# A change to a kernel

A Trainium2 kernel in raw Bass. Each change is traced through the code before it is run; then its result is given, and at the end why.

## The inputs

From the reference program:

~~~python
D_MODEL = 1024
BATCH = 1
SEQ = 256
DEPTH = 2
MEM_LEN = 256
GRID_W = 64
CHUNK = 128
Q_BLOCK = 128
EPS = 1e-6
GM_GROUPS = 4
GM_GROUP_DIM = 128
GM_WIDTH = GM_GROUPS * GM_GROUP_DIM
HEAD_DIM = 64
N_Q_HEADS = 8
N_KV_HEADS = 2
Q_PER_KV = N_Q_HEADS // N_KV_HEADS
ATT_WIDTH = N_Q_HEADS * HEAD_DIM
KV_WIDTH = N_KV_HEADS * HEAD_DIM
ROPE_THETA = 10000.0
MIX_WIDTH = GM_WIDTH + ATT_WIDTH
IN_WIDTH = 2 * GM_WIDTH + ATT_WIDTH + 2 * KV_WIDTH
SPLITS = (GM_WIDTH, 2 * GM_WIDTH, 2 * GM_WIDTH + ATT_WIDTH, 2 * GM_WIDTH + ATT_WIDTH + KV_WIDTH)
X_HEADS = 4
X_HEAD_DIM = D_MODEL // X_HEADS
N_EXPERTS = 16
EC_FACTOR = 2
EXPERT_FF = 1024
RWKV_HEADS = 8
RWKV_HEAD_DIM = 64
RWKV_DIM = RWKV_HEADS * RWKV_HEAD_DIM
DECAY_LORA = 64
ICLR_LORA = 64
GATE_LORA = 128
LNX_EPS = 64e-5
MLA_HEADS = 8
QK_NOPE_DIM = 64
QK_ROPE_DIM = 32
V_HEAD_DIM = 64
Q_LORA_RANK = 256
KV_LORA_RANK = 128
NEG_INF = -1e30
FFN_DIM = 2816
CONV_WIDTH = 3
NORM_EPS = 1e-6
MAX_POS_OFFSET = 1024
def setup_inputs(seed=0):
    out = dict(first_inputs(seed))
    for name, value in second_inputs(seed + 1).items():
        if name != "x":
            out[name + "_2"] = value
    return out
def setup_inputs(seed=0):
    import zlib
    import numpy as np
    out = dict(_drawn_inputs(seed))
    spreads = {}
    factors = {'xattn_norm_g': 4.088,
     'attn_norm_2': 2.767,
     'iclr_base_2': 2.971,
     'lnx_w_2': 6.483,
     'lnx_b_2': 6.608,
     'q_norm_2': 8.0,
     'kv_norm_2': 7.12,
     'conv_b_2': 3.676,
     'final_norm_2': 7.883,
     'ffn_norm_2': 2.969}
    for name, (base, spread) in spreads.items():
        noise = np.random.default_rng([zlib.crc32(name.encode()), seed]).standard_normal(out[name].shape)
        drawn = base * np.exp(spread * noise) if base else spread * noise
        out[name] = jnp.asarray(drawn.astype(out[name].dtype))
    for name, factor in factors.items():
        out[name] = (out[name] * factor).astype(out[name].dtype)
    return out
~~~

## The kernel

This version passes the check below. Parts that the changes do not touch are left out, as marked.

~~~python
import math
import numpy as np
import concourse.bass as bass
from concourse import mybir
from concourse.alu_op_type import AluOpType as ALU
F32 = mybir.dt.float32
F32R = mybir.dt.float32r
I32 = mybir.dt.int32
ACT = mybir.ActivationFunctionType
AX = mybir.AxisListType
P = 128
D = 1024
KD = D // P
T = 256
NT = T // P
L = 2
# ... lines 17 to 22 left out
E, CAP, FF = 16, 32, 1024
# ... lines 24 to 39 left out
SLAB = 4096
# ... lines 41 to 54 left out
GATE_SLOTS = 2
EXPERT_SLABS = [E - 1 if s < GATE_SLOTS else E for s in range(SLOTS)]
# ... lines 57 to 67 left out
    at = 0
# ... lines 69 to 77 left out
def constants():
    c = np.zeros((P, NCONST), np.float32)
    def put(name, value):
        at, width = CONST_COLS[name]
# ... lines 82 to 92 left out
    put("iota_slot", np.broadcast_to(i % CAP + 1, (P, P)))
# ... lines 94 to 113 left out
    cols, at = {}, 0
# ... lines 115 to 118 left out
PAR1, SOON1 = _layout((("mix_g", 8), ("x_g", 8), ("ffn_g", 8), ("branch_g", 8), ("b_s", GM_G), ("router", KD * E)))
PAR2, SOON2 = _layout((("attn_g", 8), ("ffn_g", 8), ("mu", 14), ("decay_base", 4), ("iclr_base", 4), ("k_k", 4),
# ... lines 121 to 131 left out
def expert_rows(v):
    v = np.reshape(v, (L, 2, P, KD // 2, -1))
    return v.transpose(0, 2, 1, 3, 4).reshape(L, P, -1)
# ... lines 135 to 137 left out
def lay_out(a):
    soon1 = np.concatenate([
        columns(a["mix_norm_g"]), columns(a["xattn_norm_g"]), expert_rows(a["ffn_norm_g"]),
        columns(np.reshape(a["branch_norm_g"], (L, 2 * GM_W))), np.swapaxes(a["gm_b_s"], 1, 2),
        expert_rows(a["w_router"])], axis=2)
    late1 = np.concatenate([
        np.asarray(a["gm_w_s"]).transpose(0, 3, 1, 2).reshape(L, P, GM_G * P),
        rows(a["gm_v_norm_g"]), rows(a["q_norm_g"]), rows(a["k_norm_g"])], axis=2)
    soon2 = np.concatenate([
        columns(a["attn_norm_2"]), columns(a["ffn_norm_2"]), columns(a["mu_shift_2"]), columns(a["decay_base_2"]),
        columns(a["iclr_base_2"]), columns(a["k_k_2"]), columns(a["k_a_2"]), columns(np.reshape(a["r_k_2"], (L, RW))),
        columns(a["lnx_w_2"]), columns(a["lnx_b_2"]), columns(a["q_norm_2"]), columns(a["kv_norm_2"]),
        columns(np.reshape(a["conv_w_2"], (L, 3 * FFN))), columns(a["conv_b_2"])], axis=2)
    late2 = np.concatenate([
        np.concatenate([a["w_decay_up_2"], a["w_iclr_up_2"]], axis=1), np.asarray(a["w_gate_up_2"])], axis=2)
    soon = np.zeros((2 * L + 1, P, SOON), np.float32)
    soon[0:L, :, 0:SOON1], soon[L:2 * L, :, 0:SOON2] = soon1, soon2
# ... lines 155 to 159 left out
AREA = 18432
# ... lines 161 to 174 left out
group("first_gate", first=[("first_gate_loaded", 16 * GATE_SLOTS)])
# ... lines 176 to 214 left out
group("res_pe", first=[("out1_full", 4), ("out2_full", 4)], second=[("out3_full", 4), ("down_full", 4)])
group("x_act", first=[("x_routed_a", 2)])
group("x_dve", first=[("x_routed_d", 2)])
group("res_dve", first=[("x_mixed", 4), ("x_attended", 4)],
      mid=[("x_first", 2)], second=[("h_mixed", 4), ("h_ffn", 4)], post=[("y_final", 2)])
group("mem_pe", first=[("xq_full", 4), ("xv0_full", 2), ("xs_full", 2), ("xv1_full", 2), ("xpT_full", 4), ("xo_full", 4)])
# ... lines 221 to 230 left out
for n in ("onehot", "gated", "tok_full", "pick_T", "gu_full", "gu_T", "tok_cols", "hid_cols", "pick", "gu_rows", "gate_silu",
          "dn_rows_a", "dn_rows_d"):
    group(n, first=[(n, E)])
group("dn_full", first=[("dn_full", 2 * E)])
# ... lines 235 to 258 left out
class Signals:
    def __init__(self, nc, ctx):
        self.of = {}
        for name, phases in GROUPS.items():
            sem = ctx.enter_context(nc.semaphore(name))
            base = 0
            for i, phase in enumerate(phases):
                per, at = sum(n for _, n in phase), 0
                for signal, n in phase:
                    assert signal not in self.of, signal
                    self.of[signal] = (sem, base, per, at, n)
                    at += n
                base += per * (L if i in (1, 3) else 1)
    def __call__(self, signal):
        return self.of[signal][0]
    def at(self, signal, l, k=None):
        sem, base, per, at, n = self.of[signal]
        k = n if k is None else k
        return sem, l * per + (base + at) + k
    def prev(self, signal, l):
        sem, base, per, at, n = self.of[signal]
        assert at + n == per and base > 0
        return sem, l * per + base
# ... lines 282 to 284 left out
def allocate(nc, ctx):
# ... lines 286 to 289 left out
    m.ring = sb("ring", SLOTS, SLAB)
    m.x = sb("x", NT, D)
    m.xn = sb("xn", NT, D)
    hT_at = -(-nc.sbuf_base // 32) * 32
    m.hT = sb("hT", KD, T)
    m.con = sb("con", NCONST)
    m.par = sb("par", NPAR)
    m.soon = sb("soon", SOON)
    m.gains = sb("gains", 2 * KD)
    m.mem_g, m.first_g = m.gains[:, 0:KD], m.gains[:, KD:]
    m.factors = sb("factors", T)
    m.stat = sb("stat", 256)
    m.cs2 = sb("cs2", 2, NT, PE_D // 2)
    area_at = -(-nc.sbuf_base // 32) * 32
    m.area = sb("area", AREA)
    m.pos_i = sb("pos_i", NT, dt=I32)
    m.ps = ctx.enter_context(nc.psum_tensor("ps", [P, 8, BANK], F32))
    m.landed = [ctx.enter_context(nc.semaphore(f"slab_landed{s}")) for s in range(SLOTS)]
    m.free = [ctx.enter_context(nc.semaphore(f"slab_free{s}")) for s in range(SLOTS)]
    m.s = Signals(nc, ctx)
    m.at, m.prev = m.s.at, m.s.prev
    def const(name):
        at, width = CONST_COLS[name]
        return m.con[:, at:at + width]
    m.const = const
    m.ident = const("ident")
    def par(cols, name):
        at, width = cols[name]
        return m.par[:, at:at + width]
    m.par1 = lambda name: par(PAR1, name)
    m.par2 = lambda name: par(PAR2, name)
    used = [0]
    def view(*shape, at=None):
        n = int(np.prod(shape))
        if at is not None:
            used[0] = at
        a = m.area[:, used[0]:used[0] + n]
        used[0] += n
        assert used[0] <= AREA, used[0]
        if len(shape) == 1:
            return a
        names = "abcd"[:len(shape)]
        return a.rearrange(f"p ({' '.join(names)}) -> p {' '.join(names)}", **dict(zip(names[1:], shape[1:])))
    m.memT = view(KD, T, at=0)
    base = used[0]
    m.ug, m.vg = view(NT, GM_W), view(NT, GM_W)
    m.raw = view(NT, 768)
    m.rot, m.kd = view(NT, HEADS_QK, HD), view(NT, NKV, 2, HD)
    m.tmp = view(2, NT * HEADS_QK * HD // 2)
    m.qT, m.kT = view(NQ // 2, T), view(NKV, T)
    m.p, m.pT = view(NQ, T), view(NQ, 2, P)
    m.merged = view(NT, 2 * GM_W)
    m.xkT = view(KD, T, at=16384)
# ... lines 343 to 355 stand in the diff
    m.wa, m.gg = view(T), view(T)
    m.lat = view(NT, LAT)
    after_lat = used[0]
    m.KK, m.A, m.LW, m.C, m.E1 = (view(PAIRS, T) for _ in range(5))
    m.y = m.KK
    flat = m.xn[:, :, :].rearrange("p t d -> p (t d)")
    m.sq, m.rs = (flat[:, i * D:(i + 1) * D].rearrange("p (a b) -> p a b", b=T) for i in (0, 1))
    m.btok, m.ktok, m.vtok = (view(PAIRS, T, at=9536 + i * PAIRS * T) for i in range(3))
    m.Arb, m.Ark = view(UNITS, P, at=12608), view(UNITS, P, at=14656)
    assert used[0] == 16704
    names = ("X", "D", "ID", "DT")
    m.mat = {n: flat[:, i * BANK:(i + 1) * BANK].rearrange("p (u s) -> p u s", s=CH) for i, n in enumerate(names)}
    m.mat["Aak"] = view(UNITS, CH, at=16704)
    m.mat["D2"], m.mat["D2T"] = view(UNITS, CH, at=after_lat + 4 * PAIRS * T), view(UNITS, CH)
    m.rb, m.WU = view(UNITS, P, at=after_lat + PAIRS * T), flat.rearrange("p (u n) -> p u n", n=P)
    m.G, m.H = view(PAIRS, NCH, HD, at=after_lat + PAIRS * T), view(PAIRS, NCH, HD, at=14656)
    m.S = view(NCH - 2, PAIRS, HD, at=9536)
    m.QT = m.C
    m.ends = view(PAIRS, NCH, at=3072)
    m.lat_junk = flat[:, D:]
    m.yaT = m.V
    m.qm, m.km, m.vm = view(NT, MH + 1, QKD, at=11584), view(NT, MH, QKD), view(NT, RW)
    m.latT = view(3, T, at=16704)
    m.pe_tmp = view(4, NT * (MH + 1) * PE_D // 2, at=9536)
    m.qmT = view(MH, T, at=after_lat + 5 * PAIRS * T)
    m.kmT = m.xn[:, :, :].rearrange("p t (h b) -> p (t h) b", b=T)
    m.pm = (view(MH, P, at=after_lat + 2 * PAIRS * T), m.hT[:, :, :])
    m.pmT = m.xn[:, :, :].rearrange("p t (h k b) -> p (t h) k b", k=2, b=P)
    m.o2T = m.K
    m.sg = m.ring[:, SG_SLOT].rearrange("p (t n) -> p t n", t=NT)
    m.m1 = view(2, BANK, at=after_lat + PAIRS * T)
    m.diag1, m.diag2 = view(NT, P, at=11584), view(NT, P, at=2 * NF * T)
    m.rope_tmp = view(2, NT * PE_D // 2, at=16384)
    m.cb = view(2, 2, T, at=2 * NF * T)
    def over(name, base, at, *shape):
        return nc.alloc_sbuf_tensor_at(name, [P, *shape], F32R, offset=base + 4 * at)
    m.act_hi, m.act_lo = over("act_hi", area_at, 0, NF, T), over("act_lo", area_at, NF * T, NF, T)
    m.hi = over("slab_hi", area_at, 12288, 2, SLAB // 2)
    m.hT_hi1 = over("hT_hi1", area_at, 10240, KD, T)
    m.hT_hi = over("hT_hi", area_at, 16384, KD, T)
    m.n1_hi = over("n1_hi", area_at, after_lat + 5 * PAIRS * T, KD, T)
    m.n1_lo = over("n1_lo", area_at, 16384, KD, T)
    m.ident_r, m.causal_r = over("ident_r", area_at, 0, P), over("causal_r", area_at, P, P)
    m.hT_lo = over("hT_lo", hT_at, 0, KD, T)
    m.ring_lo = over("ring_lo", ring_at, 0, SLOTS, SLAB)
    m.fin1 = view(D, at=7168)
    m.fin2 = m.hT[:, 0:4, :].rearrange("p k n -> p (k n)")
    return m
def slab(m, slot, k, n):
    return m.ring[:, slot, 0:k * n].rearrange("p (k n) -> p k n", n=n)
# ... lines 406 to 409 left out
def act_high_columns(m, act, dst, gain, full, base, done, banks=range(4)):
    for b in banks:
        act.wait_ge(full, base + b + 1)
# ... lines 413 to 415 left out
def dve_low_columns(m, dve, lo, hi, gain, high_done, base, done, banks=range(4)):
    for b in banks:
        dve.wait_ge(high_done, base + 2 * b + 2)
# ... lines 419 to 423 left out
        ins = m.nc.tensor.matmul(out, lhs[a], rhs[b], start=start and i == 0, stop=stop and i == 2)
# ... lines 425 to 442 left out
def act_columns(m, act, dst, gain, full, base, done):
    for b in (0, 1):
        act.wait_ge(full, base + b + 1)
# ... lines 446 to 448 left out
def dve_columns(m, dve, dst, gain, full, base, done):
    for b in (2, 3):
        dve.wait_ge(full, base + b + 1)
# ... lines 452 to 458 left out
    ins = None
# ... lines 460 to 465 left out
    ins = None
    for i, k in enumerate(ks):
        ins = m.nc.tensor.matmul(out, w[:, k, c:c + P], rhs[:, k, :], start=i == 0, stop=i == len(ks) - 1)
    return ins
def sync_start(m, sp):
    for s in range(SLOTS):
        sp.sem_inc(m.free[s], 1)
    sp.dma_start(m.ident, m.d["consts"][:, 0:P]).then_inc(m.s("ident_loaded"), 16)
    for t in range(NT):
        sp.dma_start(m.x[:, t, :], m.d["x"][0, t * P:(t + 1) * P, :]).then_inc(m.s("x_loaded"), 16)
def sync_memory(m, sp):
    done = m.s("tables_loaded")
    sp.dma_start(m.con[:, P:], m.d["consts"][:, P:]).then_inc(done, 16)
    for t in range(NT):
        sp.dma_start(m.mem_rows[:, t, :], m.d["mem"][0, t * P:(t + 1) * P, :]).then_inc(m.s("mem_loaded"), 16)
    sp.dma_start(m.gains[:, :], m.d["fix"][:, 0:2 * KD]).then_inc(done, 16)
    sp.dma_start(m.pos_i[:, :], m.d["positions"]).then_inc(done, 16)
def scalar_memory_squares(m, act):
    act.wait_ge(*m.at("mem_loaded", 0))
    act.wait_ge(*m.at("h1_sq", 0))
    act_squares(m, act, [m.mem_rows[:, t, :] for t in range(NT)], [m.xn[:, t, :] for t in range(NT)],
                [m.stat[:, 14 + t:15 + t] for t in range(NT)], D ** -0.5, m.s("m_sq"))
# ... lines 488 to 491 left out
    at = CONST_COLS["eps"][0] + eps
# ... lines 493 to 514 left out
def tensor_memory_columns(m, pe):
    pe.wait_ge(*m.at("m_rows", 0))
    pe_columns(m, m.mem_rows, m.s("m_T"))
def x_ready(m, eng, l, half):
    if l == 0:
        eng.wait_ge(*m.at("x_loaded", 0))
    else:
        eng.wait_ge(*m.at("x_routed_a", l - 1, half + 1))
        eng.wait_ge(*m.at("x_routed_d", l - 1, half + 1))
def ring_wait(m, eng, slot, held):
    eng.wait_ge(m.free[slot], held + 1)
def sync_first(m, sp, l):
    d = m.d
    def load(i, dst, src):
        g = PLAN1[i]
        ring_wait(m, sp, g.slot, l * HELD1_LAYER[g.slot] + g.held)
        sp.dma_start(dst, src).then_inc(m.landed[g.slot], 16)
    def layer(w):
        return w[bass.ds(l, 1)].rearrange("l (k p) n -> p (l k) n", p=P)
    def whole(i, w, c0, n):
        load(i, slab(m, PLAN1[i].slot, KD, n), layer(w)[:, :, c0:c0 + n])
    def half(i, w, nh, kh):
        load(i, slab(m, PLAN1[i].slot, 4, BANK), layer(w)[:, 4 * kh:4 * kh + 4, nh * BANK:(nh + 1) * BANK])
    lead = W_IN1
    ring_wait(m, sp, PLAN1[lead].slot, l * HELD1_LAYER[PLAN1[lead].slot] + PLAN1[lead].held)
    for kh in range(2):
        ks = slice(4 * kh, 4 * kh + 4)
        sp.dma_start(slab(m, PLAN1[lead].slot, KD, BANK)[:, ks], layer(d["w_in"])[:, ks, 0:BANK])\
            .then_inc(m.landed[PLAN1[lead].slot] if kh else m.s("w_in_lead"), 16)
    if l == 0:
        sync_memory(m, sp)
    for j in range(1, 4):
        whole(W_IN1 + j, d["w_in"], j * BANK, min(BANK, 1792 - j * BANK))
    for j in range(2):
        whole(W_XK + j, d["xattn_w_kv"], j * BANK, BANK)
    for j in range(4):
        half(W_OUT1 + j, d["w_out"], j // 2, j % 2)
    for j in range(2):
        whole(W_XQ + j, d["xattn_w_q"], j * BANK, BANK)
    for j in range(2):
        whole(W_XV + j, d["xattn_w_kv"], D + j * BANK, BANK)
    for j in range(4):
        half(W_XO + j, d["xattn_w_o"], j // 2, j % 2)
    def expert(name, e, n):
        w = d[name].rearrange("l e (h p c) n -> (l e) p h c n", h=2, c=4)[bass.ds(l * E + e, 1)]
        return w[:, :, n].rearrange("o p c n -> p (o c) n")
    def into_slots(first, names, e, held):
        for i, (name, n) in enumerate((name, n) for name in names for n in range(2)):
            s = first + i
            ring_wait(m, sp, s, l * HELD1_LAYER[s] + held + HELD1[s])
# ... lines 565 to 574 stand in the diff
    into_slots(GATE_SLOTS, up_down, E - 1, E - 1)
def landed1(m, pe, l, i):
    g = PLAN1[i]
    pe.wait_ge(m.landed[g.slot], l * LANDED1_LAYER[g.slot] + g.landed)
def half1(m, q):
    first, i = ((W_IN1, q // 2) if q < H_OUT else (W_OUT1, q - H_OUT) if q < H_XQ else
                (W_XQ, (q - H_XQ) // 2) if q < H_XO else (W_XO, q - H_XO))
    slot, size = PLAN1[first + i].slot, SLAB // 2
    buffer = (q - max(h for h in (H_IN, H_OUT, H_XQ, H_XO) if h <= q)) % 2
    if first == W_XQ:
        cut = lambda a: a[:, slot, :].rearrange("p (k n) -> p k n", k=KD)[:, :, buffer * T:(buffer + 1) * T]
        return first + i, m.hi[:, buffer].rearrange("p (k n) -> p k n", k=KD), cut(m.ring_lo), cut(m.ring)
    at = buffer * size if first == W_IN1 else 0
    return first + i, m.hi[:, buffer], m.ring_lo[:, slot, at:at + size], m.ring[:, slot, at:at + size]
XK_BANKS = (1, 2, 5, 5)
def tensor_first(m, pe, l):
    nc, ps, at = m.nc, m.ps, m.at
    mm = nc.tensor.matmul
    def weights(i, k=KD, n=BANK):
        landed1(m, pe, l, i)
        return slab(m, PLAN1[i].slot, k, n)
    def used(i):
        return m.free[PLAN1[i].slot]
    def parts(q, n):
        pe.wait_ge(*at("w1_lo", l, q + 1))
        hi, lo = half1(m, q)[1:3]
        return [a if len(a.shape) == 3 else a.rearrange("p (k n) -> p k n", n=n) for a in (hi, lo)]
    def into_residual(first, q0, cols, half_cols, full, next_columns):
        for j in range(4):
            nh, kh = j // 2, j % 2
            if j == 3:
                next_columns()
            if j < 2:
                pe.wait_ge(*at(cols, l, half_cols * (j + 1)))
            w = parts(q0 + j, BANK)
            for t in range(NT):
                for k in range(4):
                    start, ins = exact(m, ps[:, 4 + 2 * nh + t, :], [a[:, 4 * kh + k, t * P:(t + 1) * P] for a in columns],
                                       [a[:, k, :] for a in w], kh == 0 and k == 0, kh == 1 and k == 3)
                    if release:
                        free_released(start)
                if kh == 1:
                    ins.then_inc(m.s(full), 1)
            if j == 0:
                ins.then_inc(m.s("half_used"), 1)
            release.append(first + j)
    columns = (m.hT_hi1, m.hT_lo)
    release = []
    def free_released(ins):
        ins.then_inc(used(release.pop()), 1)
# ... lines 625 to 673 left out
    w_s = m.par1("w_s")
# ... lines 675 to 725 left out
    pe_columns(m, m.xn, m.s("br_T"))
# ... lines 727 to 760 left out
                if release:
                    free_released(ins)
        ins.then_inc(m.s("xs_full"), 1)
    memory_values(1)
    pe.wait_ge(*at("xp_rows", l))
    for b in range(4):
        mt = b // 2
        for i in range(2):
            for t in range(NT):
                ins = nc.tensor.transpose(ps[:, 4 + b, i * T + t * P:i * T + (t + 1) * P],
                                          m.xp[:, t, 2 * (b % 2) + i, mt * P:(mt + 1) * P], m.ident)
        ins.then_inc(m.s("xpT_full"), 1)
    pe.wait_ge(*at("xpT_a", l))
    pe.wait_ge(*at("xpT_d", l))
    pe.wait_ge(*at("xv1_rows", l))
    for c in range(KD):
        h = c // 2
        for mt in range(2):
            ins = mm(ps[:, c // 2, (c % 2) * T:(c % 2 + 1) * T], m.xv[:, mt, c * P:(c + 1) * P], m.xpT[:, mt, h, :],
                     start=mt == 0, stop=mt == 1)
        if c % 2:
            ins.then_inc(m.s("xo_full"), 1)
    into_residual(W_XO, H_XO, "xo_cols_d", 2, "out2_full", lambda: next_columns("x_attended", "h3_T", (0,), expert_cols))
    tensor_experts(m, pe, l, release, free_released, next_columns)
def tensor_experts(m, pe, l, release, free_released, next_columns):
    nc, ps, at, s = m.nc, m.ps, m.at, m.s
    mm = nc.tensor.matmul
    router = m.par1("router").rearrange("p (k e) -> p k e", e=E)
    for half in range(2):
        if half == 1:
            next_columns("x_attended", "h3_T", (1,), expert_cols)
        pe.wait_ge(*at("h3_cols_a", l, 2 * half + 2))
        pe.wait_ge(*at("h3_cols_d", l, 2 * half + 2))
        for t in range(NT):
            for k in range(4 * half, 4 * half + 4):
                ins = mm(ps[:, 4 + t, 0:E], m.hT[:, k, t * P:(t + 1) * P], router[:, k, :], start=k == 0, stop=k == KD - 1)
                if release:
                    free_released(ins)
            if half == 1:
                ins.then_inc(s("router_full"), 1)
    pe.wait_ge(*at("aff_rows", l))
    for t in range(NT):
        ins = nc.tensor.transpose(ps[0:E, 0, t * P:(t + 1) * P], m.aff[:, t, :], m.ident)
    ins.then_inc(s("aff_T"), 1)
    for nh in range(2):
        for t in range(NT):
            mm(ps[:, 4 + 2 * nh + t, :], m.ident, m.x[:, t, nh * BANK:(nh + 1) * BANK], start=True, stop=False,
               skip_group_check=True)
    pe.wait_ge(*at("top_found", l))
    for t in range(NT):
# ... lines 811 to 816 stand in the diff
        def slab_landed(s):
            if s >= GATE_SLOTS:
                pe.wait_ge(m.landed[s], l * LANDED1_LAYER[s] + (LANDED1[s] + 16) + e * 16)
            elif first:
# ... lines 821 to 832 stand in the diff
        ins.then_inc(s("pick_T"), 1)
        pe.wait_ge(s("tok_cols"), n)
        for k in range(KD):
            for g in range(4):
                i = 2 * (g // 2) + k // 4
                if k % 4 == 0 and g % 2 == 0:
                    slab_landed(i)
                ins = mm(ps[32 * g:32 * g + CAP, 1, :], m.tokT[:, k, :],
# ... lines 841 to 846 stand in the diff
            if c == 0:
                ins.then_inc(m.free[3], 1)
# ... lines 849 to 854 stand in the diff
                for c in range(4):
                    ins = mm(ps[32 * c:32 * c + CAP, 2 + nh, :], m.hid[:, c, half, :],
                             w[4 + half][:, c, nh * BANK:(nh + 1) * BANK], start=half == 0, stop=half == 1)
                if half == 1:
                    ins.then_inc(m.s("dn_full"), 1)
            if half == 0:
                ins.then_inc(m.free[4], 1)
        for nh in range(2):
            pe.wait_ge(m.s("dn_rows_a" if nh == 0 else "dn_rows_d"), n)
            for t in range(NT):
                ins = mm(ps[:, 4 + 2 * nh + t, :], m.pick[:, t * P:(t + 1) * P], m.dn[:, nh, :], start=False, stop=True,
                         skip_group_check=True)
                if nh == 0 and t == 0:
                    ins.then_inc(m.free[5], 1)
# ... lines 869 to 874 stand in the diff
    expert(E - 1, last=True)
def norm_squares(m, act, x_ready, done):
    sem, count = x_ready
    for t in range(NT):
        act.wait_ge(sem, count - (NT - 1 - t))
        act_squares(m, act, [m.x[:, t, :]], [m.xn[:, t, :]], [m.stat[:, t:t + 1]], D ** -0.5, done)
def two(bank):
    return bank.rearrange("p (a b) -> p a b", b=T)
S_MAX, S_SUM, S_INV = 128, 144, 160
S_XMAX, S_XSUM, S_XINV = 176, 184, 192
S_RMAX, S_RSUM, S_RINV = 200, 202, 204
S_XSCALE = 224
S_BOTH = 226
def scalar_first(m, act, l):
    nc, ps, at, s = m.nc, m.ps, m.at, m.s
    go = nc.scalar.activation
    col = lambda c: m.stat[:, c:c + 1]
    def high_columns(dst, src, gain):
        return go(dst, src, ACT.Copy, scale=gain)
    def memory_keys(b):
        act.wait_ge(*at("xk_full", l, b + 1))
        go(m.xkT[:, 2 * b:2 * b + 2, :], two(ps[:, XK_BANKS[b], :]), ACT.Copy).then_inc(s("xk_cols"), 1)
    def split(q, *buffer_used):
        i, *half = half1(m, q)
        landed1(m, act, l, i)
        if buffer_used:
            act.wait_ge(*at(buffer_used[0], l, *buffer_used[1:]))
        high(m, *half).then_inc(s("w1_hi"), 1)
    if l == 0:
        scalar_lead(m, act, l)
    act.wait_ge(*at("par1_set", l))
    act_high_columns(m, act, m.hT_hi1, m.par1("mix_g"), *at("h1_T", l, 0), s("h1_cols_a"), (0, 1))
    split(1)
    act_high_columns(m, act, m.hT_hi1, m.par1("mix_g"), *at("h1_T", l, 0), s("h1_cols_a"), (2, 3))
    x_ready(m, act, l, 1)
    act_squares(m, act, [m.x[:, t, :] for t in range(NT)], [m.xn[:, t, :] for t in range(NT)], [col(t) for t in range(NT)],
                D ** -0.5, s("h1_sq"))
    if l == 0:
        scalar_memory_squares(m, act)
    for i in range(4):
        if l == 0 and i == 2:
            scalar_memory_columns(m, act)
        if i % 2 == 0:
            split(i + 2, "half_used", i // 2 + 1)
            split(i + 3, "uv_full", i + 2)
        act.wait_ge(*at("uv_full", l, i + 1))
        if i == 0:
            act.wait_ge(*at("h1_rstd", l))
        go((m.ug, m.vg)[i // 2][:, i % 2, :], ps[:, 4 + i, :], ACT.Gelu_apprx_tanh, scale=col(64 + i % 2)).then_inc(s("uv_gelu"), 1)
    act.wait_ge(*at("uv_gelu", l))
    act_squares(m, act, [m.vg[:, t, :] for t in range(NT)], [m.xn[:, t, 0:GM_W] for t in range(NT)],
# ... lines 926 to 946 left out
    for t in range(NT):
        act.wait_ge(*at("at_rows", l, t + 1))
        for br in range(2):
            part = slice(br * GM_W, (br + 1) * GM_W)
            go(m.xn[:, t, part], m.merged[:, t, part], ACT.Square, scale=GM_W ** -0.5,
# ... lines 952 to 954 left out
    act_high_columns(m, act, m.hT_hi1, m.par1("branch_g"), *at("br_T", l, 0), s("br_cols_a"), (0, 1))
    split(H_OUT + 1, "br_xn")
    act_high_columns(m, act, m.hT_hi1, m.par1("branch_g"), *at("br_T", l, 0), s("br_cols_a"), (2, 3))
    split(H_OUT + 2, "half_used", 4)
    split(H_OUT + 3, "out1_full", 2)
    act_high_columns(m, act, m.hT_hi1, m.par1("x_g"), *at("h2_T", l, 0), s("h2_cols_a"), (0, 1))
    split(H_XQ, "out1_full")
    act_high_columns(m, act, m.hT_hi1, m.par1("x_g"), *at("h2_T", l, 0), s("h2_cols_a"), (2, 3))
# ... lines 963 to 986 left out
    for b in range(4):
        act.wait_ge(*at("xo_full", l, b + 1))
        go(m.hT_hi1[:, 2 * b:2 * b + 2, :], two(ps[:, b, :]), ACT.Copy).then_inc(s("xo_cols_a"), 1)
    split(H_XO + 2, "half_used", 5)
    split(H_XO + 3, "out2_full", 2)
    def expert_order(half):
        part = slice(half * BANK, (half + 1) * BANK)
        act.wait_ge(*at("h3_sq", l, 2 * half + 2))
        for t in range(NT):
            go(m.xn[:, t, part].rearrange("p (c i) -> p i c", c=4), m.x[:, t, part].rearrange("p (i c) -> p i c", c=4), ACT.Copy)\
                .then_inc(s("x_perm"), 1)
    for half in range(2):
# ... lines 999 to 1001 left out
        act.wait_ge(*at("x_attended", l, 2 * half + 2))
        act_squares(m, act, [m.x[:, t, part] for t in range(NT)], [m.xn[:, t, part] for t in range(NT)],
                    [col(2 * half + t) for t in range(NT)], D ** -0.5, s("h3_sq"))
# ... lines 1005 to 1008 left out
    for t in range(NT):
        go(m.aff[:, t, :], ps[:, 4 + t, 0:E], ACT.Exp, bias=col(S_RMAX + t), scale=col(64 + t), accum_out=col(S_RSUM + t))\
            .then_inc(s("router_exp"), 1)
    expert_order(1)
    gate = ps[:, 0, :].rearrange("p (c n) -> p c n", n=P)[:, :, 0:2 * CAP]
    def expert(e):
        n = e + (l * E + 1)
        act.wait_ge(s("gu_full"), n)
# ... lines 1017 to 1021 left out
    with act.Fori(0, E - 1) as e:
        expert(e)
    expert(E - 1)
    if l + 1 < L:
# ... lines 1026 to 1034 left out
def expert_columns(m, eng, l, done, b, scaled):
    eng.wait_ge(*m.at("h3_T", l, b + 1))
    for k in (2 * b, 2 * b + 1):
        scaled(m.hT[:, k, :], m.ps[:, b, (k % 2) * T:(k % 2 + 1) * T], m.par1("ffn_g")[:, k:k + 1]).then_inc(m.s(done), 1)
def gpsimd_first(m, pool, l):
    at, s = m.at, m.s
# ... lines 1041 to 1056 left out
def add_into_x(m, dve, full, base, done, halves=(0, 1)):
    for i in range(2 * halves[0], 2 * halves[-1] + 2):
        nh, t = i // 2, i % 2
        dve.wait_ge(full, base + i + 1)
        xs = m.x[:, t, nh * BANK:(nh + 1) * BANK]
        m.nc.vector.tensor_tensor(xs, xs, m.ps[:, 4 + i, :], ALU.add).then_inc(done, 1)
def bc(ap, n):
    return ap.unsqueeze(len(ap.shape)).to_broadcast([*ap.shape, n])
# ... lines 1065 to 1082 left out
def vector_mix(m, dve, l):
    v, ps, at, s = m.nc.vector, m.ps, m.at, m.s
# ... lines 1085 to 1088 left out
    low_columns("h1", m.par1("mix_g"), (0, 1))
# ... lines 1090 to 1099 left out
    for t in range(NT):
        v.scalar_tensor_tensor(m.vg[:, t, :], m.vg[:, t, :], m.stat[:, 68 + t:69 + t], m.par1("v_g"), ALU.mult, ALU.mult)\
# ... lines 1102 to 1115 left out
    v.tensor_tensor(heads, heads, bc(rstd, HD), ALU.mult)
    dve.drain()
    for h0, h1, g in ((0, NQ, 0), (NQ, HEADS_QK, 1)):
        gain = m.par1("qk_g")[:, g * HD:(g + 1) * HD].unsqueeze(1).unsqueeze(1).to_broadcast([P, NT, h1 - h0, HD])
# ... lines 1120 to 1137 left out
        ins = v.tensor_copy(m.kd[:, t], m.rot[:, t, NQ:, :].unsqueeze(2).to_broadcast([P, NKV, 2, HD]))
# ... lines 1139 to 1141 left out
    for t in range(NT):
        dve.wait_ge(*at("mix_full", l, t + 1))
        for g in range(GM_G):
            part = slice(g * P, (g + 1) * P)
            v.scalar_tensor_tensor(m.merged[:, t, part], ps[:, 4 + t, part], m.par1("b_s")[:, g:g + 1], m.ug[:, t, part],
# ... lines 1147 to 1153 left out
    for t in range(NT):
# ... lines 1155 to 1165 left out
        v.tensor_tensor(m.merged[:, t, GM_W:].rearrange("p (h d) -> p h d", d=HD),
                        ps[:, 4 * t, :].rearrange("p (h d) -> p h d", d=HD), bc(inv, HD), ALU.mult).then_inc(s("at_rows"), 1)
    dve.wait_ge(*at("br_rstd", l))
    for t in range(NT):
        for br in range(2):
            part = slice(br * GM_W, (br + 1) * GM_W)
            c = 70 + 2 * t + br
            v.tensor_scalar(m.xn[:, t, part], m.merged[:, t, part], m.stat[:, c:c + 1], None, ALU.mult).then_inc(s("br_xn"), 1)
    for half in range(2):
        split(H_OUT + half)
        dve_low_columns(m, dve, m.hT_lo, m.hT_hi1, m.par1("branch_g"), *at("br_cols_a", l, 0), s("br_cols_d"), (2 * half, 2 * half + 1))
# ... lines 1177 to 1179 left out
    low_columns("h2", m.par1("x_g"), (0,))
    add_into_x(m, dve, *at("out1_full", l, 0), s("x_mixed"), (1,))
def vector_memory(m, dve, l):
    v, ps, at, s = m.nc.vector, m.ps, m.at, m.s
    split, low_columns = vector_parts(m, dve, l)
    split(H_XQ)
    low_columns("h2", m.par1("x_g"), (1,))
# ... lines 1187 to 1198 left out
    for t in range(NT):
# ... lines 1200 to 1203 left out
        v.tensor_tensor(m.xp[:, t], m.xp[:, t], bc(inv, T), ALU.mult).then_inc(s("xp_rows"), 1)
# ... lines 1205 to 1212 left out
    add_into_x(m, dve, *at("out2_full", l, 0), s("x_attended"), (0,))
    split(H_XO + 3)
    expert_columns(m, dve, l, "h3_cols_d", 1, dve_scaled(m))
    add_into_x(m, dve, *at("out2_full", l, 0), s("x_attended"), (1,))
def dve_scaled(m):
    return lambda dst, src, gain: m.nc.vector.tensor_scalar(dst, src, gain, None, ALU.mult)
def vector_route(m, dve, l):
    v, ps, at, s = m.nc.vector, m.ps, m.at, m.s
    expert_columns(m, dve, l, "h3_cols_d", 3, dve_scaled(m))
    rstd = m.stat[:, 64:66]
    dve.wait_ge(*at("router_full", l))
    mx = m.stat[:, S_RMAX:S_RMAX + NT]
    v.tensor_reduce(mx, ps[:, 4:6, 0:E], axis=AX.X, op=ALU.max)
    dve.drain()
    dve.wait_ge(*at("h3_rstd", l))
    v.scalar_tensor_tensor(mx, mx, -1.0, rstd, ALU.mult, ALU.mult).then_inc(s("router_max"), 1)
    dve.wait_ge(*at("router_exp", l))
    inv = m.stat[:, S_RINV:S_RINV + NT]
    v.reciprocal(inv, m.stat[:, S_RSUM:S_RSUM + NT])
    dve.drain()
    v.tensor_tensor(m.aff, m.aff, bc(inv, E), ALU.mult).then_inc(s("aff_rows"), 1)
    dve.wait_ge(*at("aff_T", l))
    work, slots, best = m.work[0:E], m.slots[0:E], m.best[0:E]
    v.tensor_copy(work[:, 0, :], ps[0:E, 0, 0:T])
    dve.drain()
    for r in range(CAP // 8):
        v.max(best, work[:, r % 2, :])
        dve.drain()
        v.match_replace(work[:, 1 - r % 2, :], best, work[:, r % 2, :], -1.0)
        dve.drain()
    left = work[:, CAP // 8 % 2, :]
    v.tensor_scalar(m.mask[0:E], left, 0.0, None, ALU.is_lt)
    dve.drain()
    v.tensor_tensor_scan(slots, m.const("ones")[0:E, 0:1].to_broadcast([E, T]), m.mask[0:E], 0.0, ALU.mult, ALU.add)
    dve.drain()
    v.tensor_tensor(slots, slots, m.mask[0:E], ALU.mult).then_inc(s("top_found"), 1)
    dve.wait_ge(*at("top_T", l))
    v.tensor_copy(m.topc, ps[:, 1, 0:NT * E].rearrange("p (t e) -> p t e", e=E)).then_inc(s("topc_set"), 1)
    dve.wait_ge(*at("topc_set", l))
    expert_places(m, l, 0)
def expert_places(m, l, e):
    v, s = m.nc.vector, m.s
    for t in range(NT):
        ins = v.tensor_scalar(m.onehot[:, t, :], m.const("iota_slot")[:, 0:CAP], m.topc[:, t, bass.ds(e, 1)],
                              m.stat[:, 64 + t:65 + t], ALU.is_equal, ALU.mult)
    ins.then_inc(s("onehot"), 1)
    for t in range(NT):
        ins = v.tensor_scalar(m.gated[:, t, :], m.const("iota_slot"), m.topc[:, t, bass.ds(e, 1)], m.aff[:, t, bass.ds(e, 1)],
                              ALU.is_equal, ALU.mult)
    ins.then_inc(s("gated"), 1)
# ... lines 1263 to 1277 stand in the diff
                vector_set_par(m, dve, l + 1, "soon1_loaded", "par1_set")
            else:
                vector_second_par(m, dve, 0)
                v.tensor_tensor(m.first_g, m.first_g, m.par2("attn_g"), ALU.mult).then_inc(s("gain_set"), 1)
        dve.wait_ge(s("gate_silu"), n)
        v.tensor_tensor(m.hid.rearrange("p c h n -> p c (h n)"), m.sil, up, ALU.mult).then_inc(s("hid_cols"), 1)
        dve.wait_ge(s("dn_full"), 2 * n)
        v.tensor_copy(m.dn[:, 1, :], ps[:, 3, :]).then_inc(s("dn_rows_d"), 1)
    with dve.Fori(0, E - 1) as e:
        expert(e)
    expert(E - 1, last=True)
    for nh in range(2):
        dve.wait_ge(*at("acc_full", l, nh + 1))
        v.tensor_copy(m.x[:, 1, nh * BANK:(nh + 1) * BANK], ps[:, 5 + 2 * nh, :]).then_inc(s("x_routed_d"), 1)
        if nh == 0 and l + 1 < L:
            dve.wait_ge(*at("w1_hi", l + 1, 1))
            low(m, *half1(m, 0)[1:]).then_inc(s("w1_lo"), 1)
        elif nh == 0:
            vector_split2(m, dve, 0, 0)
def vector_between(m, dve):
    dve.wait_ge(*m.at("fin1_loaded", 0))
    dve.wait_ge(*m.at("f1_rstd", 0))
    dve.wait_ge(*m.at("n1_T", 0))
    for t in range(NT):
        m.nc.vector.scalar_tensor_tensor(m.x[:, t, :], m.x[:, t, :], m.stat[:, 80 + t:81 + t], m.fin1, ALU.mult, ALU.mult)\
            .then_inc(m.s("x_first"), 1)
def scalar_between(m, act):
    x_ready(m, act, L, 1)
# ... lines 1306 to 1312 stand in the diff
    d = m.d
    after_first = [L * n for n in HELD1_LAYER]
    def free(i):
        g = PLAN2[i]
        ring_wait(m, sp, g.slot, l * HELD2[g.slot] + (after_first[g.slot] + g.held))
    def load(i, dst, src):
        sp.dma_start(dst, src).then_inc(m.landed[PLAN2[i].slot], 16)
    def layer(name):
        return d[name][bass.ds(l, 1)].rearrange("l (k p) n -> p (l k) n", p=P)
    def whole(i, name, c0, k=KD, n=BANK, k0=0):
        free(i)
        load(i, slab(m, PLAN2[i].slot, k, n), layer(name)[:, k0:k0 + k, c0:c0 + n])
    lat0 = SHIFT_TILES * P + QL
    free(W_IN2)
    for part in range(2):
        cols = slice(part * T, (part + 1) * T)
        sp.dma_start(slab(m, PLAN2[W_IN2].slot, KD, BANK)[:, :, cols], layer("w_in_2")[:, :, cols])\
            .then_inc(m.landed[PLAN2[W_IN2].slot] if part else m.s("w_in2_lead"), 16)
    for j in range(1, 4):
        whole(W_IN2 + j, "w_in_2", j * BANK)
    free(W_LAT)
    keys, kv_up, q_up = lat_slab(m)
    load(W_LAT, keys, layer("w_in_2")[:, :, lat0:lat0 + KVL + PE_D])
    load(W_LAT, kv_up, layer("w_kv_up_2"))
    load(W_LAT, q_up, layer("w_q_up_2"))
    for j in range(4):
        whole(W_GATES + j, "w_in_2", SHIFT_TILES * P + LAT + j * BANK)
    whole(W_ORW, "w_out_rwkv_2", 0, k=4, n=D)
    whole(W_OMLA, "w_out_mla_2", 0, k=4, n=D)
    for j in range(2):
        whole(W_OUT2 + j, "w_out_2", j * BANK)
    for j in range(NUP):
        i = W_UP + j
        free(i)
        if j == 1:
            sp.wait_ge(*m.at("merged", l))
        w = layer("w_ffn_up_2")
        for part in range(2):
            load(i, up_slab(m, i)[:, part], w[:, :, part * FFN + j * T:part * FFN + (j + 1) * T])
    for j in range(NDN):
        whole(W_DN + j, "w_ffn_down_2", 0, k=min(4, NF - 4 * j), n=D, k0=4 * j)
def lat_slab(m):
    r = m.ring[:, PLAN2[W_LAT].slot]
    a = KD * (KVL + PE_D)
    b = a + MH * 2 * NOPE
    return (r[:, 0:a].rearrange("p (k n) -> p k n", k=KD), r[:, a:b].unsqueeze(1),
            r[:, b:b + 2 * MH * QKD].rearrange("p (k n) -> p k n", k=2))
def up_slab(m, i):
    return m.ring[:, PLAN2[i].slot].rearrange("p (g k n) -> p g k n", g=2, k=KD)
def landed2(m, eng, l, i):
    g = PLAN2[i]
    eng.wait_ge(m.landed[g.slot], l * LANDED2[g.slot] + (L * LANDED1_LAYER[g.slot] + g.landed))
def tensor_second(m, pe, l):
    nc, ps, at, s = m.nc, m.ps, m.at, m.s
    mm = nc.tensor.matmul
# ... lines 1368 to 1447 left out
    for j, src in ((1, m.o2T), (0, m.yaT)):
        if j == 0:
            pe.wait_ge(*at("ya_cols", l))
        w = weights((W_ORW, W_OMLA)[j], 4, D)
# ... lines 1452 to 1460 left out
    for half in range(2):
        pe.wait_ge(*at("merged", l, 2 * (half + 1)))
        pe_columns(m, m.xn, s("merged_T"), (2 * half, 2 * half + 1))
# ... lines 1464 to 1503 left out
    order = DOWN_ORDER[l]
# ... lines 1505 to 1523 left out
DOWN_ORDER = [(0, 1, 2, 3)] * (L - 1) + [(0, 2, 1, 3)]
def up_bank(j, g):
    return (2 * j + g + 4) % 8
def first_ready(m, eng, l, half):
    if l == 0:
        x_ready(m, eng, L, half)
    else:
        eng.wait_ge(*m.at("h_ffn", l - 1, 2 * half + 2))
def half2(m, l, q):
    if q >= H_OUT2:
        slot, half = PLAN2[W_OUT2 + (q - H_OUT2) // 2].slot, slice(q % 2 * (SLAB // 2), (q % 2 + 1) * (SLAB // 2))
        return m.hi[:, (q + l) % 2], m.ring_lo[:, slot, half], m.ring[:, slot, half]
    slot, half = PLAN2[W_IN2 + q // 2].slot, slice(q % 2 * T, (q % 2 + 1) * T)
    cut = lambda a: a[:, slot, :].rearrange("p (k n) -> p k n", k=KD)[:, :, half]
    return m.hi[:, (q + l) % 2].rearrange("p (k n) -> p k n", k=KD), cut(m.ring_lo), cut(m.ring)
def ffn_half(m, l, q):
    i = W_UP + q // 2
    half = slice(q % 2 * (SLAB // 2), (q % 2 + 1) * (SLAB // 2))
# ... lines 1542 to 1547 left out
    at = 0
# ... lines 1549 to 1557 left out
def tensor_rwkv(m, pe, l, landed, used):
    nc, ps, at, s, M = m.nc, m.ps, m.at, m.s, m.mat
    mm = nc.tensor.matmul
    tiles = [(p, t) for p in range(PAIRS) for t in range(NT)]
    def wait(signal, k=None):
# ... lines 1563 to 1626 left out
    blocks(0, M["DT"], M["D"])
    fill("second")
    blocks(1, M["D"], M["DT"])
# ... lines 1630 to 1646 left out
    blocks(1, M["D"], M["DT"])
# ... lines 1648 to 1667 left out
    blocks(2, M["D"], M["D2T"])
# ... lines 1669 to 1694 left out
    def outputs(g, lhs, rhs, first, last):
        for p, t in tiles[4 * g:4 * g + 4]:
            c0 = (p % 2) * T + t * P
            for h in range(2):
                ins = mm(ps[h * HD:(h + 1) * HD, 4 + g, c0:c0 + P], lhs(p, t, h), rhs[:, unit(p, t, h), :],
                         start=first(p, t), stop=last, skip_group_check=True)
# ... lines 1701 to 1754 left out
    nc, ps, at, s = m.nc, m.ps, m.at, m.s
    mm = nc.tensor.matmul
# ... lines 1757 to 1860 left out
def scalar_second(m, act, l):
    nc, ps, at, s = m.nc, m.ps, m.at, m.s
# ... lines 1863 to 1995 left out
    act_high_columns(m, act, m.hT_hi, m.par2("ffn_g"), *at("n2_T", l, 0), s("n2_cols_a"))
# ... lines 1997 to 2016 left out
    if l + 1 < L:
# ... lines 2018 to 2032 left out
def scalar_rwkv(m, act, l):
    ps, at, s, M = m.ps, m.at, m.s, m.mat
    go = m.nc.scalar.activation
    rows = [0]
    def wait(signal, k=None):
# ... lines 2038 to 2060 left out
    block(3, "D", 2)
# ... lines 2062 to 2065 left out
    block(9, "D", 0)
# ... lines 2067 to 2085 left out
def gpsimd_second(m, pool, l):
    at, s = m.at, m.s
    if l:
        pool.wait_ge(*at("merged_T", l - 1))
    else:
        pool.wait_ge(*at("x_attended", L - 1))
# ... lines 2092 to 2097 left out
    pool.dma_start(m.soon[:, :], m.d["soon"][l + L + 1]).then_inc(s("soon2_loaded"), 16)
# ... lines 2099 to 2127 left out
def tiles_bc(par):
    return bc(par, T)
def vector_second(m, dve, l):
    v, ps, at, s = m.nc.vector, m.ps, m.at, m.s
# ... lines 2132 to 2195 left out
    for i in range(4):
        nh, t = i // 2, i % 2
        dve.wait_ge(*at("br2_full", l, 4 + i + 1))
        for j in range(2):
            v.tensor_tensor(m.m1[:, j, :], m.sg[:, t, j * D + nh * BANK:j * D + (nh + 1) * BANK], ps[:, 4 * j + i, :], ALU.mult)
        dve.drain()
        v.tensor_tensor(m.xn[:, t, nh * BANK:(nh + 1) * BANK], m.m1[:, 0, :], m.m1[:, 1, :], ALU.add).then_inc(s("merged"), 1)
# ... lines 2203 to 2214 left out
    def low_columns(banks):
        dve_low_columns(m, dve, m.hT_lo, m.hT_hi, m.par2("ffn_g"), *at("n2_cols_a", l, 0), s("n2_cols_d"), banks)
# ... lines 2217 to 2252 left out
    if l + 1 < L:
# ... lines 2254 to 2256 left out
    for i, b in enumerate(DOWN_ORDER[l]):
# ... lines 2258 to 2261 left out
        if l + 1 < L and i == 1:
# ... lines 2263 to 2273 left out
def vector_rwkv(m, dve, l):
    v, ps, at, s, M = m.nc.vector, m.ps, m.at, m.s, m.mat
    tt, stt = v.tensor_tensor, v.scalar_tensor_tensor
    def wait(signal, k=None):
# ... lines 2278 to 2305 left out
    chunk_mask("D", 2, "low16")
    wait("prod_masked", 2)
    tt(M["ID"], M["D"], eye, ALU.add).then_inc(s("prod_masked"), 1)
# ... lines 2309 to 2343 left out
        ins = tt(chunk(m.G, c), inner(c), m.const("eye64").unsqueeze(1).to_broadcast(tall), ALU.add)
# ... lines 2345 to 2347 left out
        ins = tt(chunk(m.H, c), inner(c), ends[:, :, c].unsqueeze(2).to_broadcast(tall), ALU.mult)
# ... lines 2349 to 2361 left out
    v, ps, at, s = m.nc.vector, m.ps, m.at, m.s
# ... lines 2363 to 2377 left out
def vector_mla(m, dve, l):
    v, ps, at, s = m.nc.vector, m.ps, m.at, m.s
# ... lines 2380 to 2420 left out
    def normalise(i):
# ... lines 2422 to 2427 left out
        tt(rows, rows, bc(inv, (t + 1) * P), ALU.mult).then_inc(s("p2_rows"), 1)
# ... lines 2429 to 2443 left out
def scalar_end(m, act):
    for t in range(NT):
        act.wait_ge(*m.at("h_ffn", L - 1, 2 * t + 2))
        act_squares(m, act, [m.x[:, t, :]], [m.xn[:, t, :]], [m.stat[:, t:t + 1]], D ** -0.5, m.s("f2_sq"))
def gpsimd_end(m, pool):
    pool.wait_ge(*m.at("up_act", L - 1))
    pool.dma_start(m.fin2, m.d["fix"][:, 2 * KD + D:2 * KD + 2 * D]).then_inc(m.s("fin2_loaded"), 16)
    at = CONST_COLS["eps"][0]
# ... lines 2452 to 2457 left out
def vector_end(m, dve):
    dve.wait_ge(*m.at("fin2_loaded", 0))
    for t in range(NT):
        dve.wait_ge(*m.at("f2_rstd", 0, t + 1))
        m.nc.vector.scalar_tensor_tensor(m.xn[:, t, :], m.x[:, t, :], m.stat[:, 66 + t:67 + t], m.fin2, ALU.mult, ALU.mult)\
            .then_inc(m.s("y_final"), 1)
def sync_end(m, sp, out):
    for t in range(NT):
        sp.wait_ge(*m.at("y_final", 0, t + 1))
        sp.dma_start(out[0, t * P:(t + 1) * P, :], m.xn[:, t, :]).then_inc(m.s("out_stored"), 16)
    sp.wait_ge(*m.at("out_stored", 0))
    sp.wait_ge(*m.prev("soon2_loaded", L))
BIG = ("x", "mem", "w_in", "w_out", "xattn_w_q", "xattn_w_kv", "xattn_w_o", "w_gate", "w_up", "w_down", "w_in_2",
       "w_q_up_2", "w_kv_up_2", "w_out_rwkv_2", "w_out_mla_2", "w_out_2", "w_ffn_up_2", "w_ffn_down_2")
def build(nc, d, out):
    from contextlib import ExitStack
    with ExitStack() as ctx:
# ... lines 2475 to 2478 left out
        def _(sp):
            sync_start(m, sp)
            for l in range(L):
                sync_first(m, sp, l)
            for l in range(L):
                sync_second(m, sp, l)
            sync_end(m, sp, out)
        @block.gpsimd
        def _(pool):
            gpsimd_start(m, pool)
            for l in range(L):
                gpsimd_first(m, pool, l)
            for l in range(L):
# ... lines 2492 to 2494 left out
        def _(act):
            for l in range(L):
                scalar_first(m, act, l)
            for l in range(L):
# ... lines 2499 to 2501 left out
        def _(dve):
            for l in range(L):
                vector_first(m, dve, l)
            for l in range(L):
# ... lines 2506 to 2508 left out
        def _(pe):
            for l in range(L):
                tensor_first(m, pe, l)
            for l in range(L):
                tensor_second(m, pe, l)
def kernel(**inputs):
# ... lines 2515 to 2521 left out
    out = nc.dram_tensor("out_0", (1, T, D), F32, kind="ExternalOutput").ap()
# ... lines 2523 to 2525 left out
~~~

## The check

Each version is built for the chip and then run in the instruction-level simulator with its race detector on. The run must end, and the outputs must be finite and agree with the reference within bounds. A version can fail by a data race, a semaphore race, a deadlock, NaN or inf, wrong values, a read of memory that it has not written, or a refusal by the build. The simulator fills memory that was never written with NaN and refuses most reads of bytes that still belong to an earlier tile.

## Change 1, to the kernel above

~~~diff
--- before.py
+++ after.py
@@ -343,13 +343,13 @@
     m.xqT, m.xv = view(KD, T, at=base), view(NT, D)
     m.xp, m.xpT = view(NT, XH, T), view(NT, XH, T)
     m.mem_rows = view(NT, D, at=7424)
-    m.aff = view(NT, E, at=base)
+    m.first_gate = view(GATE_SLOTS, 4, D, at=base)
+    m.aff = view(NT, E, at=14336)
     m.work = view(2, T)
     m.mask, m.slots = view(T), view(T)
     m.best = view(8)
     m.topc = view(NT, E)
     m.onehot, m.gated = view(NT, CAP), view(NT, P)
-    m.first_gate = m.area[:, AREA - GATE_SLOTS * SLAB:].rearrange("p (g k n) -> p g k n", g=GATE_SLOTS, n=D)
     m.tokT, m.gu, m.sil, m.hid = view(KD, CAP), view(BANK), view(4, 64), view(4, 2, CAP)
     m.pick, m.dn = view(T), view(2, BANK)
     m.R, m.K, m.V = view(PAIRS, T, at=0), view(PAIRS, T), view(PAIRS, T)
@@ -565,10 +565,10 @@
             sp.dma_start(slab(m, s, 4, D), expert(name, e, n)).then_inc(m.landed[s], 16)
     up_down = ("w_up", "w_down")
     into_slots(0, ("w_gate",), 1, 0)
-    into_slots(GATE_SLOTS, up_down, 0, 0)
-    sp.wait_ge(*m.at("out2_full", l))
+    sp.wait_ge(*m.at("xo_full", l))
     for n in range(2):
         sp.dma_start(m.first_gate[:, n], expert("w_gate", 0, n)).then_inc(m.s("first_gate_loaded"), 16)
+    into_slots(GATE_SLOTS, up_down, 0, 0)
     with sp.Fori(1, E - 1) as e:
         into_slots(GATE_SLOTS, up_down, e, e)
         into_slots(0, ("w_gate",), e + 1, e)
@@ -811,6 +811,13 @@
         ins = nc.tensor.transpose(ps[:, 1, t * E:(t + 1) * E], m.slots[0:E, t * P:(t + 1) * P], m.ident[0:E, 0:E])
     ins.then_inc(s("top_T"), 1)
     w = [slab(m, s, 4, D) for s in range(SLOTS)]
+    def gather(n):
+        pe.wait_ge(s("onehot"), n)
+        for k in range(KD):
+            for t in range(NT):
+                ins = mm(ps[:, 2, k * CAP:(k + 1) * CAP], m.xn[:, t, k * P:(k + 1) * P], m.onehot[:, t, :],
+                         start=t == 0, stop=t == NT - 1)
+        ins.then_inc(s("tok_full"), 1)
     def expert(e, first=False, last=False):
         n = e + (l * E + 1)
         gate_up = [m.first_gate[:, i] if first and i < GATE_SLOTS else w[i] for i in range(4)]
@@ -821,12 +828,6 @@
                 pe.wait_ge(*at("first_gate_loaded", l))
             else:
                 pe.wait_ge(m.landed[s], l * LANDED1_LAYER[s] + LANDED1[s] + e * 16)
-        pe.wait_ge(s("onehot"), n)
-        for k in range(KD):
-            for t in range(NT):
-                ins = mm(ps[:, 0, k * CAP:(k + 1) * CAP], m.xn[:, t, k * P:(k + 1) * P], m.onehot[:, t, :],
-                         start=t == 0, stop=t == NT - 1)
-        ins.then_inc(s("tok_full"), 1)
         pe.wait_ge(s("gated"), n)
         for t in range(NT):
             ins = nc.tensor.transpose(ps[:, 3, t * P:(t + 1) * P], m.gated[:, t, :], m.ident)
@@ -841,6 +842,8 @@
                          gate_up[i][:, k % 4, (g % 2) * BANK:(g % 2 + 1) * BANK], start=k == 0, stop=k == KD - 1)
                 if k % 4 == 3 and g % 2 == 1 and (i >= GATE_SLOTS or not first):
                     ins.then_inc(m.free[i] if i < 3 else m.s("gu_full"), 1)
+        if not last:
+            gather(n + 1)
         pe.wait_ge(m.s("gu_rows"), n)
         for c in range(4):
             ins = nc.tensor.transpose(ps[:, 0, c * P:(c + 1) * P], m.gu[:, c::4], m.ident)
@@ -849,6 +852,8 @@
         ins.then_inc(m.s("gu_T"), 1)
         pe.wait_ge(m.s("hid_cols"), n)
         pe.wait_ge(m.s("pick"), n)
+        if not last:
+            pe.wait_ge(s("tok_cols"), n + 1)
         for half in range(2):
             slab_landed(4 + half)
             for nh in range(2):
@@ -869,6 +874,7 @@
             if last:
                 ins.then_inc(s("acc_full"), 1)
     pe.wait_ge(*at("x_perm", l))
+    gather(l * E + 1)
     expert(0, first=True)
     with pe.Fori(1, E - 1) as e:
         expert(e)
@@ -1263,15 +1269,18 @@
 def vector_experts(m, dve, l):
     v, ps, at, s = m.nc.vector, m.ps, m.at, m.s
     up = ps[:, 0, :].rearrange("p (c n) -> p c n", n=P)[:, :, 2 * CAP:]
+    def token_columns(n):
+        dve.wait_ge(s("tok_full"), n)
+        v.tensor_tensor(m.tokT, ps[:, 2, 0:KD * CAP].rearrange("p (k c) -> p k c", c=CAP), bc(m.par1("ffn_g"), CAP), ALU.mult)\
+            .then_inc(s("tok_cols"), 1)
+    token_columns(l * E + 1)
     def expert(e, last=False):
         n = e + (l * E + 1)
-        dve.wait_ge(s("tok_full"), n)
-        v.tensor_tensor(m.tokT, ps[:, 0, 0:KD * CAP].rearrange("p (k c) -> p k c", c=CAP), bc(m.par1("ffn_g"), CAP), ALU.mult)\
-            .then_inc(s("tok_cols"), 1)
         dve.wait_ge(s("pick_T"), n)
         v.tensor_copy(m.pick, ps[:, 3, 0:T]).then_inc(s("pick"), 1)
         if not last:
             expert_places(m, l, e + 1)
+            token_columns(n + 1)
         else:
             dve.wait_ge(s("tok_cols"), n)
             if l + 1 < L:
@@ -1306,7 +1315,7 @@
     act_squares(m, act, [m.x[:, t, :] for t in range(NT)], [m.xn[:, t, :] for t in range(NT)],
                 [m.stat[:, 16 + t:17 + t] for t in range(NT)], D ** -0.5, m.s("f1_sq"))
 def gpsimd_between(m, pool):
-    pool.wait_ge(*m.at("x_attended", L - 1))
+    pool.wait_ge(m.s("gu_full"), (L - 1) * E + 1)
     pool.dma_start(m.fin1, m.d["fix"][:, 2 * KD:2 * KD + D]).then_inc(m.s("fin1_loaded"), 16)
     gpsimd_rstd(m, pool, 0, "f1", "f1_sq", 16, NT, 0)
 def sync_second(m, sp, l):
~~~

### Trace

1. The diff, hunk by hunk.
 - Views: `m.first_gate` moves to `at=base`. `m.aff` and the ten views after it move to `at=14336`.
 - `sync_first`: the two first-gate DMAs wait for `xo_full` instead of `out2_full`. The expert 0 up/down loads are issued after them.
 - `tensor_experts`: a new `gather(n)` writes bank 2 instead of bank 0. It runs one expert ahead and signals `tok_full`. A wait for `tok_cols` n+1 is added before the down matmuls.
 - `vector_experts`: a new `token_columns(n)` reads bank 2 and also runs one expert ahead.
 - `gpsimd_between`: the fin1 DMA waits for `gu_full` 17 instead of `x_attended`.

2. Space, in F32 columns of the 18432-column area. `memT` takes 0..2048, so base = 2048. `first_gate` is 2*4*1024 = 8192, giving 2048..10240. From 14336:
 - aff 32 to 14368, work 512 to 14880, mask and slots 512 to 15392, best 8 to 15400, topc 32 to 15432.
 - onehot 64 and gated 256 to 15752, tokT 256 to 16008, gu 512 to 16520, sil 256 to 16776, hid 256 to 17032.
 - pick 256 to 17288, dn 1024 to 18312.

 The assert `used[0] <= AREA` holds. The next view, `m.R`, names `at=0`, so nothing shifts behind it. `first_gate[:, n]` is [P, 4, D], the same shape as before.

3. Does the first-gate DMA land on live bytes? Columns 2048..10240 hold xqT (2048..4096), xv (..6144), xp (..8192) and xpT (..10240). The last readers are the xo matmuls of `m.xv` and `m.xpT`, and `ins.then_inc(m.s("xo_full"), 1)` comes at c = 1, 3, 5, 7. `m.at("xo_full", l)` without k means all four. xp is read by PE transposes issued earlier, and xqT belongs to the earlier score stage. The Trainium skill's TensorE page says matmuls start and complete in program order, so the fourth increment covers them. Vector's write of xp and the writes of xpT and xv are waited for by PE (`xp_rows`, `xpT_a`, `xpT_d`, `xv1_rows`) before these matmuls. `hT_hi1` starts at 10240, exactly past the end, so out2's operands are untouched. This explains why the earlier wait suffices.

4. Can the SP reorder stall? Slots 0 and 1 for gate 1 are requested before the wait, as before. The XO slabs are loaded earlier in the same queue, so `xo_full` needs nothing behind the wait. The expert 0 up/down loads follow. Each slot still sees its loads in the same order, so the `landed` counts `LANDED1[s] + 16 + e*16` keep their meaning. `first_gate_loaded` is waited for only at its full 32 per layer, so the two DMAs sharing it are safe.

5. What lives at 14336..18312 when aff and its neighbours are first written? `hi` is at 12288, so buffer 1 is 14336..16384. It is written by `split(H_XO + 3, ...)`, read by Vector's low split and by PE in `into_residual`. ACT writes aff only after `router_full`, which a later PE matmul signals; PE had waited for `w1_lo` before using that half. So every buffer 1 access is complete. xkT, 16384..18432, feeds the scores, also earlier on PE. aff, work, mask, slots, best, topc and the rest each have their writers before their readers, under the same names as before.

6. Does the next stage overwrite these views too soon? At the expert tail, half 0 of layer l+1 is split into buffer 0, 12288..14336, which ends where aff starts. In the printed code for layer l+1, buffer 1 is written by `split(1)` after h1_T columns, which need PE transposes placed after the experts. For the second block `half2(m, 0, 0)` is also buffer 0. The left-out ACT tail is not printed; the printed Vector tail asks only for half 0.

7. fin1 takes 7168..8192, now inside `first_gate`. Its DMA must follow expert 0's gate reads in layer 1. `gu_full` has its own semaphore with E per layer; the value (2-1)*16+1 = 17 is layer 1's first expert. The increment sits at k = 7, g = 3, i = 3, the last matmul of the block, after the k = 0..7 gate reads at g = 0, 1. PE had waited for both gate DMAs. The read is therefore ordered before the overwrite. Pool's wait needs only PE progress, which needs Pool's already queued norms.

8. Bank 2 on entry: h3 columns last occupied it. PE waits for `h3_cols_a` 4 and `h3_cols_d` 4, so its reader is done before `gather(l*E+1)`. Within a gather each k is a closed pair, t = 0 with start and t = 1 with stop, in its own 32 columns. The next start clears bits of the bank but not data, and no earlier pair is added to again.

9. Expert 0 of layer 0: n = 1.
 - Vector's `expert_places(0)` gives onehot 1, PE's gather gives tok_full 1, Vector's `token_columns(1)` gives tok_cols 1.
 - PE transposes gated into bank 3 (pick_T 1), waits for tok_cols 1 and runs the gate/up matmuls into bank 1.
 - Vector copies pick, makes onehot 2, then waits for tok_full 2.
 - PE's gather(2) waits for onehot 2, already reachable, and signals tok_full 2. Vector writes tokT and then waits for gate_silu 1. PE goes on to gu_rows 1 and the bank 0 transposes, so ACT can supply it.

 No cycle closes.

10. Does early work overwrite a live operand? tokT for n+1 is written after tok_full n+1, issued on PE behind every gate/up matmul that reads tokT n. onehot n+1 replaces onehot n after Vector's own earlier wait for tok_full n. gated n+1 follows pick_T n. xn stays fixed after `x_perm`, which is waited for before the first gather.

11. Bank 2 turns over twice per expert. The down matmuls write `ps[32 * c:32 * c + CAP, 2 + nh, :]`; `pe.wait_ge(s("tok_cols"), n + 1)` puts Vector's read first. gather(n+2) comes in the next expert, after PE's wait for `dn_rows_a` n, ACT's evacuation count. ACT's copy line is left out, but the wait is printed for nh = 0, bank 2. Bank 0 now holds only transposes, reused after `hid_cols` n. In expert 0 its aff_T contents were consumed before `top_found`.

12. Middle and last trips. e = 7 gives n = 8 and gather(9). The loop's e = 14 gives n = 15 and gather(16), with onehot 16 from `expert_places(15)`. expert(15) is last, makes no gather, and tok_cols 16 was already waited for at n = 15. Each signal totals 16 per layer, matching the groups. In layer 1 the first gather is 17. Vector's last-trip wait for tok_cols 16 precedes the `par` overwrite, so `ffn_g` is no longer read.

13. Operands: `ps[:, 2, 0:256]` viewed as [P, 8, 32] is Vector's only PSUM tensor input, with ffn_g in SBUF; the output tokT is SBUF. This is legal. The riskiest new access is gather(n+1) sharing bank 2 with the down results, closed by the `tok_cols` n+1 and `dn_rows_a` waits. The moved views close through PE order and `gu_full`. No fault follows from the printed lines, so the forecast is a pass, with the left-out ACT tail as the remaining doubt.

Verdict before the run: it passes the check (chance of passing: 88 in 100).

### Result

The version passed the check. It also gave the right result on a Trainium2 chip.

## Why change 1 passed

A near version failed with a data race:

~~~text
RaceCondition: Single-core race (core 0)
WRITE(area) without proper synchronization with prior op WRITE(area) that updates first_gate to 64, but this WRITE only waited on first_gate >= 32. Both are SDMA packets (numbered per (queue, engine) ring, over the whole run, in the order their producers registered them): prior is packets on HWDGE queue of SP (qSPDynamicHW) engines 0,1,2,3,4,5,6,7,8,9,10,11,12,13,14,15 (#145 on engine 0); current is packets on SWDGE queue 0 (qPoolDynamic) engines 0,1,2,3,4,5,6,7,8,9,10,11,12,13,14,15 (#6 on engine 0): different DMA queues, and nothing but a waited semaphore orders packets across queues. Remedy [cut]
[cut]
~~~

From that version to this one:

~~~diff
--- before.py
+++ after.py
@@ -1316,5 +1316,5 @@
                 [m.stat[:, 16 + t:17 + t] for t in range(NT)], D ** -0.5, m.s("f1_sq"))
 def gpsimd_between(m, pool):
-    pool.wait_ge(*m.at("x_attended", L - 1))
+    pool.wait_ge(m.s("gu_full"), (L - 1) * E + 1)
     pool.dma_start(m.fin1, m.d["fix"][:, 2 * KD:2 * KD + D]).then_inc(m.s("fin1_loaded"), 16)
     gpsimd_rstd(m, pool, 0, "f1", "f1_sq", 16, NT, 0)
~~~

The most fragile place is the Pool load of `m.fin1`. `m.fin1 = view(D, at=7168)` covers columns 7168 to 8192. `m.first_gate`, now at `at=base`, covers 2048 to 10240 and contains it. In the kernel before the change, `first_gate` began at AREA - 8192 = 10240, so the two did not meet and the `x_attended` wait was enough.

The near version kept `pool.wait_ge(*m.at("x_attended", L - 1))`. That count follows `out2_full` and says nothing of the gate DMAs, which SP issues after `xo_full`. The message names this pair: the SP write that brings `first_gate` to 64 (layer 1, two DMAs of 16 after layer 0's 32) and the Pool write, ordered only behind 32.

`pool.wait_ge(m.s("gu_full"), (L - 1) * E + 1)` waits for 17. PE raises it on expert 0's last gate/up matmul of layer 1, after waiting for `first_gate_loaded` at 64 and after the gate reads. It therefore orders both the DMA writes and the reads before fin1. The deciding rule, in the message and on the Trainium skill's DMA page, is that only a waited semaphore orders packets across queues.

The trace in hindsight. The forecast was right. Step 7 decided it: the value 17, its place on k = 7, g = 3, i = 3, and PE's earlier wait for both gate DMAs recount correctly. It spoke mainly of reads before the overwrite; the near run shows the write pair, which the same PE wait covers.

Step 1 is false in "the ten views after it": from `work` to `dn` there are thirteen. Step 2's sum nevertheless includes all of them and ends correctly at 18312.

Step 6 rested partly on the left-out ACT tail, and step 11 on ACT's unprinted copy. The passing run settles those doubts for the simulator, and the chip run gave the right result.

To carry over. When a buffer filled by DMA moves over the target of a DMA on another queue, check that the later DMA waits on a count that follows both the earlier DMA's full completion and the last read of its data.
